# A change to a kernel

A Trainium2 kernel in raw Bass. Each change is traced through the code before it is run; then its result is given, and at the end why.

## The inputs

From the reference program:

~~~python
D_MODEL = 1024
BATCH = 1
SEQ = 256
DEPTH = 2
DEC_BATCH = 1
DEC_SEQ = 1024
PAST_LEN = 256
GRID_W = 64
N_ATTN_LAYERS = (DEPTH + 1) // 2
N_REC_LAYERS = DEPTH // 2
HY_WIDTH = D_MODEL // 2
HEAD_DIM = 64
ATTN_HEADS = (D_MODEL // 2) // HEAD_DIM
KV_HEADS = ATTN_HEADS // 4
KV_GROUP = ATTN_HEADS // KV_HEADS
Q_BLOCK = 128
ROPE_THETA = 10000.0
FILTER_BANDS = 16
FILTER_EMB = 2 * FILTER_BANDS + 1
FILTER_HIDDEN = 64
E_IN = 3 * HY_WIDTH + (ATTN_HEADS + 2 * KV_HEADS) * HEAD_DIM
REC_HEAD_DIM = 128
REC_HEADS = D_MODEL // REC_HEAD_DIM
REC_CHUNK = 32
N_EXPERTS = 16
EXPERT_HIDDEN = D_MODEL
CAPACITY_FACTOR = 2
EPS = 1e-6
HYENA_SLOW_DECAY = -math.log(1e-2) / 1.5
HYENA_FAST_DECAY = -math.log(1e-2) / 0.3
kernel_name = 'hybrid_diffusion_hyena_gqa_hgrn2_ec_step'
~~~

The reference program's inputs, by name, type and shape:

~~~text
x_prompt: float32 [1, 256, 1024]
x_sample: float32 [1, 1024, 1024]
cache_k: float32 [1, 1, 256, 2, 64]
cache_v: float32 [1, 1, 256, 2, 64]
state_rec: float32 [1, 1, 2, 8, 128, 128]
c: float32 [1, 1024]
c_ctx: float32 [1024]
mod_w: float32 [2, 1024, 6144]
mod_b: float32 [2, 6144]
norm_mix_g: float32 [2, 1024]
norm_ffn_g: float32 [2, 1024]
e_w_in: float32 [1, 1024, 2304]
e_conv_w: float32 [1, 3, 1536]
e_conv_b: float32 [1, 1536]
f_w1: float32 [1, 33, 64]
f_b1: float32 [1, 64]
f_freq: float32 [1, 64]
f_w2: float32 [1, 64, 64]
f_b2: float32 [1, 64]
f_w3: float32 [1, 64, 512]
f_decay: float32 [1, 512]
hy_bias: float32 [1, 512]
q_norm_g: float32 [1, 64]
k_norm_g: float32 [1, 64]
e_w_out: float32 [1, 1024, 1024]
r_w_in: float32 [1, 1024, 5120]
r_lb_logits: float32 [1, 2, 1024]
r_onorm_g: float32 [1, 1024]
r_w_out: float32 [1, 1024, 1024]
router_w: float32 [2, 1024, 16]
moe_w_gu: float32 [2, 16, 1024, 2048]
moe_w_down: float32 [2, 16, 1024, 1024]
final_norm_g: float32 [1024]
~~~

## The kernel

This version passes the check below. Parts that the changes do not touch are left out, as marked.

~~~python
import math
from contextlib import ExitStack
import numpy as np
import concourse.bass as bass
from concourse import mybir
F32 = mybir.dt.float32
U32 = mybir.dt.uint32
ALU = mybir.AluOpType
ACT = mybir.ActivationFunctionType
AX_X = mybir.AxisListType.X
P = 128
D = 1024
KD = D // P
LC, LL = 256, 1024
T = LC + LL
NT = T // P
CT = LC // P
DEPTH = 2
EPS = 1e-6
HW = D // 2
HD, NH, NKV = 64, 8, 2
PAST = 256
RH, RD = 8, 128
NE = 16
FH = D
CAP = [2 * LC // NE, 2 * LL // NE]
PIECES = [(0, 2, 0), (2, 4, 1), (6, 4, 1)]
SEQS = [(0, LC), (LC, LL)]
ROWS = {}
# ... lines 30 to 35 left out
class Count:
    def __init__(self, sem, start=0):
        self.sem, self.start, self.n = sem, start, 0
# ... lines 39 to 44 left out
    def link(self, eng, ins):
        self.give(ins)
        self.wait(eng)
def scope(nc, ctx, tag):
    sems = []
    def clear():
        if sems:
            nc.clear_and_free_semaphores(sems)
            nc.all_engine_barrier()
    ctx.callback(clear)
    def sb(name, shape, dt=F32):
        return ctx.enter_context(nc.sbuf_tensor(f"{tag}_{name}", shape, dt))
    def ps(name, shape, dt=F32):
        return ctx.enter_context(nc.psum_tensor(f"{tag}_{name}", shape, dt))
    def sem(name):
# ... lines 60 to 65 stand in the diff
KH = KD // 2
class LayerModulation:
    def __init__(self, nc, A, S, layer, w, psm, pst, sb, sem):
        self.nc, self.A, self.S, self.layer, self.w, self.psm, self.pst = nc, A, S, layer, w, psm, pst
        self.row, self.brow = sb("row", [P, MOD_G, 512]), sb("brow", [P, MOD_G, 512])
        self.bias_in, self.bias_zero, self.w_used, self.row_ready = sem("bias_in"), sem("bias_zero"), sem("w_used"), sem("row_ready")
        self.col_tr, self.tr_used, self.stored = sem("col_tr"), sem("tr_used"), sem("stored")
        self.w_in = [sem(f"mod_in{i}") for i in range(MOD_RING)]
# ... lines 74 to 146 left out
def modulation(nc, A, S, filt, room):
    with ExitStack() as ctx:
        sb, ps, sem = scope(nc, ctx, "mod")
# ... lines 150 to 155 left out
        block = ctx.enter_context(nc.Block())
        @block.sync
        def _(sp):
            n = 0
            for name, (at, rows) in ROWS.items():
                src = A[name]
                flat = {1: "(r p) -> r p", 2: "a (r p) -> (a r) p", 3: "a b (r p) -> (a b r) p"}[len(src.shape)]
                sp.dma_start(pack[at:at + rows, :], src.rearrange(flat, p=P)).then_inc(pack_in, 16)
                n += 16
            assert n == 16 * len(ROWS)
            sp.dma_start(S["ident"][:, :], A["k_ident"]).then_inc(pack_in, 16)
        filter_tensor, filter_scalar, filter_vector = hyena_filter(nc, A, filt, room, block, sb, ps, sem)
        @block.sync
        def _(sp):
            mod.load_weights(sp)
        @block.scalar
        def _(act):
            mod.load_bias(act)
            act.wait_ge(col_ready, 1)
            at = ROWS["c_ctx"][0]
            nc.scalar.activation(S["scond"][:, :, :].rearrange("p c k -> p (c k)"), S["vec"][:, at:at + 2 * KD],
                                 ACT.Silu).then_inc(cond_ready, 1)
            for part in range(4):
                filter_scalar(act, part)
            mod.store(act)
        @block.tensor
        def _(pe):
            pe.wait_ge(pack_in, 16 * (len(ROWS) + 1))
            nc.tensor.transpose(pst[:, 0:NROWS], pack[0:NROWS, :], S["ident"][0:NROWS, 0:NROWS]).then_inc(packed, 1)
            filter_tensor(pe, 0)
            pe.wait_ge(cond_ready, 1)
            for g in range(MOD_G):
                mod.multiply(pe, g)
                filter_tensor(pe, g + 1)
            mod.transpose(pe)
        @block.vector
        def _(dve):
            mod.zero(dve)
            dve.wait_ge(packed, 1)
            nc.vector.tensor_copy(S["vec"][:, :], pst[:, 0:NROWS]).then_inc(col_ready, 1)
            filter_vector(dve, 0)
            for g in range(MOD_G):
                mod.add_bias(dve, g)
# ... lines 199 to 205 stand in the diff
        junk = sb("junk", [P, 2, D])
        ssq, rstd = sb("ssq", [P, NT]), sb("rstd", [P, NT])
        NPS = 6
        pst = [ps(f"ps{i}", [P, 512]) for i in range(NPS)]
        x_in = [sem(f"x{t}") for t in range(NT)]
        squared, inverted, v_steps, rooted, scaled, tr, ev_a, ev_v = (sem(n) for n in (
            "squared inverted v rooted scaled tr ev_a ev_v").split())
        block = ctx.enter_context(nc.Block())
        units = [(t0, n, c, k) for t0, n, c in PIECES for k in range(KD)]
        groups = [(t0, n) for t0, n, _ in PIECES]
        @block.sync
# ... lines 217 to 222 stand in the diff
                for t in range(t0, t0 + n):
                    act.wait_ge(x_in[t], 16)
                    if t >= 2:
                        act.wait_ge(squared, t - 1)
                    nc.scalar.activation(junk[:, t % 2, :], x[:, t, :], ACT.Square,
                                         accum_out=ssq[:, t:t + 1]).then_inc(squared, 1)
                act.wait_ge(inverted, g + 1)
                nc.scalar.activation(rstd[:, t0:t0 + n], rstd[:, t0:t0 + n], ACT.Sqrt).then_inc(rooted, 1)
            for u, (t0, n, c, k) in enumerate(units):
                if u % 2 == 0:
                    act.wait_ge(tr, u + 1)
                    nc.scalar.activation(hnT[:, k, t0 * P:(t0 + n) * P], pst[u % NPS][:, 0:n * P], ACT.Identity,
                                         bias=S["modcol"][:, layer, shift, c, k:k + 1],
                                         scale=S["modcol"][:, layer, scale, c, k:k + 1]).then_inc(ev_a, 1)
# ... lines 237 to 253 left out
        def _(pe):
            for u, (t0, n, c, k) in enumerate(units):
                pe.wait_ge(scaled, t0 + n)
                if u >= NPS:
                    prev = u - NPS
                    pe.wait_ge(ev_v if prev % 2 else ev_a, prev // 2 + 1)
                for i in range(n):
# ... lines 261 to 277 stand in the diff
        ZAT = {0: 1, LC: LC + 3}
# ... lines 279 to 291 stand in the diff
                pe.wait_ge(u_ready, i + 1)
                for g, (t0, n, _) in enumerate(PIECES):
# ... lines 294 to 344 left out
                    r = nc.vector.tensor_scalar(out[:, o:o + ln], z[:, tile % NZ, a:a + ln], S["vec"][:, wc:wc + 1],
                                                S["vec"][:, bc:bc + 1], ALU.mult, ALU.add)
# ... lines 347 to 358 left out
def hyena_filter(nc, A, filt, room, block, sb, ps, sem):
# ... lines 360 to 374 left out
    loaded, v_steps, mm, sined, w_ready, h_mm, h_ready, a_ready, summed, ab, abs_ready = (
        sem("loaded"), sem("f_v"), sem("mm"), sem("sined"), sem("w_ready"), sem("h_mm"), sem("h_ready"),
        sem("a_ready"), sem("summed"), sem("ab"), sem("abs_ready"))
    LOADS = 9 * 16
    steps = Count(v_steps)
    @block.sync
    def _(sp):
        for dst, src in ((feats, A["k_feats"]), (w1, A["f_w1"][0]), (w2, A["f_w2"][0]), (w3, A["f_w3"][0]),
                         (offs, A["k_offsets"])):
            sp.dma_start(dst[:, :], src).then_inc(loaded, 16)
        for j, name in enumerate(("f_b1", "f_freq", "f_b2")):
            sp.dma_start(cols[:, j:j + 1], A[name][0].rearrange("(p a) -> p a", a=1)).then_inc(loaded, 16)
        sp.dma_start(decay[:, :], A["f_decay"].broadcast_to([P, HW])).then_inc(loaded, 16)
# ... lines 388 to 423 left out
    def vector(dve, part):
# ... lines 425 to 443 left out
        else:
# ... lines 445 to 448 left out
            for t in range(NT):
                nc.vector.tensor_tensor(filt[:, t, :], filt[:, t, :], rsum[:, 0 if t < CT else 1, :], ALU.mult)
    return tensor, scalar, vector
CONV = [
# ... lines 453 to 464 stand in the diff
        U, H = sb("U", [P, 2, 2, HW]), sb("H", [P, 2, 2, HW])
        cross = sb("cross", [P, 2, 2, HW])
# ... lines 467 to 493 stand in the diff
                c, f = units[n]
                t0, tt, fw = (0, 1, 96) if c == 0 else (CT, 4, P)
# ... lines 496 to 515 left out
            def inverse_c():
# ... lines 517 to 519 left out
                for ch in range(4):
                    for a in range(2):
                        for r in range(2):
                            at = (ch % 2) * 2 * P + a * P
# ... lines 524 to 555 left out
        def _(act):
            def evens(n, j, bank, done):
                fw = CONV[units[n][0]][1]
                act.wait_ge(done, n + 1)
                if n or j:
                    act.wait_ge(y_ready if j == 0 else split_u, n if j == 0 else n + 1)
                nc.scalar.activation(even[0:fw, :, :], bank[0:fw, 0, :, :], ACT.Copy).then_inc(copied, 1)
            for n in range(NUNIT):
                evens(n, 0, psu, u_mm)
                evens(n, 1, psh, h_mm)
        @block.vector
        def _(dve):
            steps = Count(v_steps)
            TT, STT = nc.vector.tensor_tensor, nc.vector.scalar_tensor_tensor
            def split(n, j, x, bank, done):
                fw = CONV[units[n][0]][1]
                dve.wait_ge(copied, 2 * n + j + 1)
                TT(x[0:fw, 0, :, :], even[0:fw, :, :], bank[0:fw, 1, :, :], ALU.add)
                TT(x[0:fw, 1, :, :], even[0:fw, :, :], bank[0:fw, 1, :, :], ALU.subtract).then_inc(done, 1)
# ... lines 575 to 589 left out
            def outputs(c, ch, a, src):
                o, ln = SEQS[c]
                at = ROWS["hy_bias"][0] + ch
# ... lines 593 to 595 left out
            for n in range(NUNIT):
# ... lines 597 to 599 left out
                if n == 1:
                    dve.wait_ge(c_mm, 1)
                    for ch in range(4):
                        for a in range(2):
                            at = (ch % 2) * 2 * P + a * P
# ... lines 605 to 611 left out
                    outputs(1, ch, a, (psu, psh)[a][:, ch // 2, ch % 2, :])
# ... lines 613 to 624 stand in the diff
        ck = sb("ck", [P, PAST // P, NKV, HD])
        ckd = sb("ckd", [P, PAST // P, NKV, 2, HD])
        ra, rb = sb("ra", [P, NHQ, 2, 2, 16]), sb("rb", [P, NHQ, 2, 2, 16])
        cos, sin = sb("cos", [P, LL // P, 2, 16]), sb("sin", [P, LL // P, 2, 16])
        gain = sb("gain", [P, 2, HD])
        ss = sb("ss", [P, NT, NHQ])
        psq = [ps(f"psq{i}", [P, 512]) for i in range(2)]
# ... lines 632 to 638 stand in the diff
            sem("tr"), sem("tr_used"), sem("c_dup"), sem("stored"), sem("kv_out"), sem("gains"))
# ... lines 640 to 647 stand in the diff
            sp.dma_start(gain[:, 1, :], A["k_norm_g"].broadcast_to([P, HD])).then_inc(loaded, 16)
            sp.dma_start(ck[:, :, :, :], A["cache_k"][0, 0].rearrange("(t p) g d -> p t g d", p=P)).then_inc(loaded, 16)
            sp.dma_start(v[:, CT:CT + PAST // P, :], A["cache_v"][0, 0].rearrange("(t p) g d -> p t (g d)", p=P)).then_inc(loaded, 16)
            for t in range(CT):
                sp.wait_ge(r_ready, t + 1)
                sp.dma_start(out_k[t * P:(t + 1) * P], z[:, t % 2, QW:]).then_inc(k_stored[t], 16)
# ... lines 654 to 660 left out
        def _(pe):
            def transposes(n, src_q, src_k):
# ... lines 663 to 670 left out
                m.then_inc(tr, 1)
            for t in range(NT + 1):
                if t < NT:
# ... lines 674 to 683 stand in the diff
                    m.then_inc(mm, 1)
# ... lines 685 to 722 left out
        def _(dve):
# ... lines 724 to 729 left out
            for t in range(NT):
# ... lines 731 to 756 left out
                if t >= 2:
# ... lines 758 to 767 stand in the diff
    groups = [[tl[g:g + 4] for g in range(0, len(tl), 4)] for tl in tiles]
    gfirst = [sum(len(g) for g in groups[:i]) for i in range(N + 1)]
# ... lines 770 to 777 stand in the diff
        t_ps = ps("t_ps", [P, 512])
        o_ps = ps("o_ps", [P, 512])
        qk, maxed, exped, normed, v_steps, tr, act_out, dve_out, pv, o_out = (
# ... lines 781 to 786 stand in the diff
                eng.wait_ge(act_out, n - d)
# ... lines 788 to 790 left out
        def _(pe):
# ... lines 792 to 807 left out
            def products(i, a0, a1):
# ... lines 809 to 858 left out
        def _(dve):
# ... lines 860 to 893 left out
            for i in range(N):
# ... lines 895 to 901 left out
                    normalise(i + 1, 1)
# ... lines 903 to 936 stand in the diff
                    sp.wait_ge(scaled, t - NB + 1)
                sp.dma_start(x[:, t % NB, :], x_in(t)).then_inc(x_ins[t % NB], 16)
        @block.gpsimd
        def _(pool):
            for t in range(NT):
                pool.wait_ge(scaled, t + 1)
                pool.dma_start(xn_dram[t * P:(t + 1) * P, :], xn[:, t % 2, :]).then_inc(xn_stored[t % 2], 16)
            for i in range(2):
                pool.wait_ge(xn_stored[i], 16 * len(range(i, NT, 2)))
        @block.tensor
        def _(pe):
            def transposes(t):
                pe.wait_ge(scaled, t + 1)
                if t:
                    pe.wait_ge(hn_out, t)
                for k in range(KD):
                    m = nc.tensor.transpose(pst[:, k * P:(k + 1) * P], xn[:, t % 2, k * P:(k + 1) * P], S["ident"][:, :])
                m.then_inc(tr, 1)
            for t in range(NT):
                if t >= NB:
                    pe.wait_ge(gated, t - NB + 1)
# ... lines 958 to 968 stand in the diff
            transposes(NT - 1)
        @block.vector
        def _(dve):
            steps = Count(v_steps)
            dve.wait_ge(g_in, 32)
# ... lines 974 to 1009 left out
SW = 256
def load_expert(sp, A, layer, w, w_in, j, e):
    if j < 8:
        jj, part = divmod(j, 2)
        c0 = part * FH + jj * SW
        src = A["moe_w_gu"][layer, e, :, c0:c0 + SW]
# ... lines 1016 to 1025 stand in the diff
        work = sb("work", [NE, T])
        top = sb("top", [NE, 2, max(CAP)])
        topi = sb("topi", [NE, 2, max(CAP)], U32)
        topf = sb("topf", [NE, 2, max(CAP)])
        lg = ps("lg", [P, 512])
# ... lines 1031 to 1038 stand in the diff
            ring = expert_w[:, :, :, :].rearrange("p j k n -> p (j k n)").rearrange("p (s j k n) -> p s j k n", s=MOD_RING, j=4, k=KH)
            mod = LayerModulation(nc, A, S, layer + 1, ring, pa, lg, sb, sem)
# ... lines 1041 to 1047 stand in the diff
                if mod and j % 4 == 0:
                    sp.wait_ge(mod.w_used, 4 * (MOD_RING + j // 4 + 1))
# ... lines 1050 to 1056 stand in the diff
                                         start=(k == 0), stop=(k == KD - 1), tile_position=(0, 32 * g))
            m.then_inc(mm, 1)
            pe.wait_ge(lt_out, 1)
            for g, (t0, n, _) in enumerate(PIECES):
# ... lines 1061 to 1087 left out
        def _(act):
            act.wait_ge(subbed, 1)
            nc.scalar.activation(aff[:, :, :], aff[:, :, :], ACT.Exp).then_inc(exped, 1)
            if mod:
                mod.load_bias(act)
                mod.store(act)
# ... lines 1094 to 1139 left out
def experts(nc, A, S, tag, layer, xn_dram, x_dram, idx, idx_four, gates, w, w_in, hnT):
    CP, CL = CAP
    CC = CP + CL
    NF = FH // P
    with ExitStack() as ctx:
        sb, ps, sem = scope(nc, ctx, tag)
# ... lines 1146 to 1154 left out
        xl_in, xc_in, gu_mm, silued, multiplied, tr, xT_out, ol_mm, oc_mm, ol_out, oc_out, l_added, c_added = (
            sem("xl_in"), sem("xc_in"), sem("gu_mm"), sem("silued"), sem("multiplied"), sem("tr"), sem("xT_out"),
            sem("ol_mm"), sem("oc_mm"), sem("ol_out"), sem("oc_out"), sem("l_added"), sem("c_added"))
        gate_in = sem("gate_in")
        block = ctx.enter_context(nc.Block())
        ring = hnT[:, :, :].rearrange("p k (s c) -> p k s c", c=CC)
# ... lines 1161 to 1324 left out
NZU = NT // 2
NP_STEPS = 3 * NZU + NT
def rec_order():
    def unit(h, d, ps, tail):
# ... lines 1329 to 1331 left out
        proj = lambda i: [((h, ("p", n - NP_STEPS)) if n >= NP_STEPS else (h + 1, ("p", n))) for n in ps[i] if n >= NP_STEPS or h + 1 < RH]
# ... lines 1333 to 1341 left out
        last = h == RH - 1
# ... lines 1343 to 1348 left out
    first = lambda *ns: [(0, ("p", n)) for n in ns]
# ... lines 1350 to 1352 left out
    for h in range(RH):
        ps0 = [[0], [1], [2], [3], [4, 5], [], [], [9, 10], [6, 7, 8]]
        if h == 0:
# ... lines 1356 to 1367 stand in the diff
        X, X8 = sb("X", [P, T]), sb("X8", [P, T])
        ring = sb("ring", [P, 5, T])
        Qi = sb("Qi", [P, 2, T])
        St = sb("St", [P, 2, NT, RD])
        kT = sb("kT", [P, NT, RD])
        AT = sb("AT", [P, NT, P])
# ... lines 1374 to 1383 left out
        lb = sb("lb", [P, 2, RH])
        oml = sb("oml", [P, 2, RH])
        lbt = sb("lbt", [P, 2, RH])
# ... lines 1387 to 1394 stand in the diff
             "z_mm z_out v lb_e lb_d q_clamped q_sig zc_clamped f_exp f_ready log_f x_ready tot_e pre exped "
             "post k_tr kT_out g_full g_free g_clamped g_sig o_out o_sq ms_ready rstd y_ready yT_ready fin_ready").split())
        a_steps = sem("a")
        block = ctx.enter_context(nc.Block())
# ... lines 1399 to 1413 left out
        @block.sync
        def _(sp):
# ... lines 1416 to 1439 stand in the diff
                i = NP_STEPS * h + n
                if n in (0, NZU, 2 * NZU):
                    pe.wait_ge(w_in[n // NZU], 16 * (h + 1))
                if n == 3 * NZU:
                    pe.wait_ge(w_in[3], 16 * (h + 1))
                    pe.wait_ge(w_in[4], 16 * (h + 1))
                if i >= 3:
                    pe.wait_ge(z_out, i - 2)
                for k in range(KD):
                    if n < 3 * NZU:
                        c0 = n % NZU * 2 * P
# ... lines 1451 to 1465 left out
            def step(h, tok):
# ... lines 1467 to 1500 left out
                    into_banks(h, "yT", lambda o, t: nc.tensor.transpose(o, y[:, t, :], S["ident"][:, :]))
# ... lines 1502 to 1587 left out
        def _(dve):
            steps = Count(v_steps)
            TT, TS, STT = nc.vector.tensor_tensor, nc.vector.tensor_scalar, nc.vector.scalar_tensor_tensor
# ... lines 1591 to 1625 left out
            def step(h, tok):
# ... lines 1627 to 1729 left out
                elif kind == "fin":
# ... lines 1731 to 1733 left out
                    for b, (t0, nt) in enumerate(BANKS):
# ... lines 1735 to 1739 left out
                        elif d == 1 and i == DK:
# ... lines 1741 to 1743 left out
                            last = TT(at, at, dtmp[:, 0:nt, :], ALU.add)
                        else:
                            j = {(0, L32): 0, (0, L16): 1, (0, L8): 2, (0, DK): 3, (1, L64): 4, (1, L32): 5, (1, L16): 6, (1, L8): 7}[(d, i)]
                            last = nc.vector.copy_predicated(at, maskb[:, j:j + 1, :].broadcast_to([P, nt, P]), src)
# ... lines 1748 to 1766 left out
                elif kind == "norm":
                    dve.wait_ge(o_sq, h + 1)
                    steps.link(dve, nc.vector.reduce_sum(ms[:, :], ring[:, 3, :].rearrange("p (t e) -> p t e", e=RD), AX_X))
                    TS(ms[:, :], ms[:, :], 1.0 / RD, EPS, ALU.mult, ALU.add).then_inc(ms_ready, 1)
                    g = zg[:, h % 2, :, :]
                    steps.link(dve, TT(g, g, y[:, :, :], ALU.mult))
                elif kind == "y":
                    dve.wait_ge(rstd, h + 1)
# ... lines 1775 to 1783 stand in the diff
                        dve.wait_ge(yT_ready, 3 * h + b + 1)
            at = ROWS["r_lb_logits"][0]
            logits = S["vec"][:, at:at + 2 * RH].rearrange("p (s h) -> p s h", s=2)
# ... lines 1787 to 1808 left out
def final_norm(nc, A, S, x_dram, out):
    with ExitStack() as ctx:
        sb, ps, sem = scope(nc, ctx, "fn")
# ... lines 1812 to 1815 left out
        x_in = [sem(f"x{t}") for t in range(NT)]
        g_in, squared, v_steps, inverted, rooted, ready, stored = (sem(n) for n in (
            "g_in squared v inverted rooted ready stored").split())
        block = ctx.enter_context(nc.Block())
        pairs = range(0, NT, 2)
        @block.sync
        def _(sp):
            for t in range(NT):
                sp.dma_start(x[:, t, :], x_dram[t * P:(t + 1) * P, :]).then_inc(x_in[t], 16)
                if t == 1:
                    sp.dma_start(gain[:, :], A["final_norm_g"].rearrange("(a d) -> a d", a=1).broadcast_to([P, D])).then_inc(g_in, 16)
            for t in range(NT):
                sp.wait_ge(ready, t + 1)
                sp.dma_start(out(t), x[:, t, :]).then_inc(stored, 16)
            sp.wait_ge(stored, 16 * NT)
        @block.scalar
        def _(act):
            for t0 in pairs:
                for t in (t0, t0 + 1):
                    act.wait_ge(x_in[t], 16)
                    if t >= 2:
                        act.wait_ge(squared, t - 1)
                    nc.scalar.activation(junk[:, t % 2, :], x[:, t, :], ACT.Square, accum_out=ssq[:, t:t + 1]).then_inc(squared, 1)
                act.wait_ge(inverted, t0 // 2 + 1)
                nc.scalar.activation(ssq[:, t0:t0 + 2], ssq[:, t0:t0 + 2], ACT.Sqrt).then_inc(rooted, 1)
        @block.vector
        def _(dve):
            steps = Count(v_steps)
            for t0 in pairs:
                dve.wait_ge(squared, t0 + 2)
                s = ssq[:, t0:t0 + 2]
                steps.link(dve, nc.vector.tensor_scalar(s, s, 1.0 / D, EPS, ALU.mult, ALU.add))
                nc.vector.reciprocal(s, s).then_inc(inverted, 1)
                dve.wait_ge(rooted, t0 // 2 + 1)
                if t0 == 0:
                    dve.wait_ge(g_in, 16)
                for t in (t0, t0 + 1):
                    nc.vector.scalar_tensor_tensor(x[:, t, :], x[:, t, :], ssq[:, t:t + 1], gain[:, :], ALU.mult, ALU.mult).then_inc(ready, 1)
def build_step(nc, A, O, W):
    def rows(t_dram):
        return lambda t: t_dram[t * P:(t + 1) * P, :]
# ... lines 1857 to 1886 stand in the diff
        def mixer(layer):
# ... lines 1888 to 1903 stand in the diff
    f32 = np.float32
    out = {"k_ident": np.eye(P, dtype=f32)}
    feats, offs = [], []
    for _, ln in SEQS:
# ... lines 1908 to 1914 left out
    for tag, (_, ln), (n, fw, nf) in (("c", SEQS[0], CONV[0]), ("l", SEQS[1], CONV[1])):
# ... lines 1916 to 1940 left out
_OUTS = [("y_prompt", (1, LC, D)), ("y_sample", (1, LL, D)), ("new_k", (1, 1, LC, NKV, HD)), ("new_v", (1, 1, LC, NKV, HD)),
         ("new_state", (1, 1, 2, RH, RD, RD))]
_SCRATCH = [("mod", (DEPTH, 2, 6 * D)), ("xm0", (T, D)), ("xm1", (T, D)), ("xn", (T, D)),
# ... lines 1944 to 1948 left out
    arrays, A = {}, {}
# ... lines 1950 to 1954 left out
        A[name] = nc.dram_tensor(f"in_{name}", a.shape, mybir.dt.from_np(a.dtype), kind="ExternalInput").ap()
    O = {name: nc.dram_tensor(f"out_{name}", shape, F32, kind="ExternalOutput").ap() for name, shape in _OUTS}
    W = {name: nc.dram_tensor(f"scratch_{name}", shape, F32, kind="Internal").ap() for name, shape in _SCRATCH}
# ... lines 1958 to 1960 left out
~~~

## The check

Each version is built for the chip and then run in the instruction-level simulator with its race detector on. The run must end, and the outputs must be finite and agree with the reference within bounds. A version can fail by a data race, a semaphore race, a deadlock, NaN or inf, wrong values, a read of memory that it has not written, or a refusal by the build. The simulator fills memory that was never written with NaN and refuses most reads of bytes that still belong to an earlier tile. The race detector takes semaphore waits and drains, with what follows from them, as order. Queue order serves between TensorE's matmuls and transposes, except in the row-tile case below; on another engine it does not order a compute instruction's write after an earlier compute instruction's read, whatever the distance. It also counts as data races, when nothing orders them, two engines on one PSUM bank and 32-partition quadrant, reads included; two matmuls from different row tiles of one tiling mode into one bank and quadrant; and two Pool instructions in which different Q7 cores both read or both write the same 16 partitions, the cores being counted from each operand's start partition. A wait on an engine's compute instruction covers its earlier compute instructions. Most reads of SBUF or PSUM bytes last written under another tensor's name are refused, padding included.

## Change 1, to the kernel above

~~~diff
--- before.py
+++ after.py
@@ -60,6 +60,13 @@
         sems.append(nc.alloc_semaphore(f"{tag}_{name}"))
         return sems[-1]
     return sb, ps, sem
+class Early:
+    def __init__(self, nc, sem, name, shape, offset, sems, dt=F32):
+        self.t = nc.alloc_sbuf_tensor_at(name, shape, dt, offset=offset)
+        self.loaded = [sem(f"{name}_in{i}") for i in range(sems)]
+SB_END = 229344
+EARLY = {"hin_w": SB_END - 40 * 1024, "cv_fwd": SB_END - 16 * 1024, "qkv_w": 141248 - 24 * 1024, "op0_w": SB_END - 32 * 1024,
+         "op0_gate": SB_END - 40 * 1024, "rt_w": 187 * 1024, "rec_w": SB_END - 20 * 1024, "op1_gate": SB_END - 28 * 1024}
 MOD_G = 3
 MOD_RING = 3
 MOD_SLOTS = 2 * MOD_G
@@ -199,7 +206,7 @@
                 filter_vector(dve, g + 1)
             dve.wait_ge(col_ready, 1)
             mod.columns(dve)
-def norm_transpose(nc, A, S, tag, x_dram, layer, shift, scale, hnT):
+def norm_transpose(nc, A, S, tag, x_dram, layer, shift, scale, hnT, next_loads):
     with ExitStack() as ctx:
         sb, ps, sem = scope(nc, ctx, tag)
         x = sb("x", [P, NT, D])
@@ -217,6 +224,7 @@
         def _(sp):
             for t in range(NT):
                 sp.dma_start(x[:, t, :], x_dram(t)).then_inc(x_in[t], 16)
+            next_loads(sp)
         @block.scalar
         def _(act):
             for g, (t0, n) in enumerate(groups):
@@ -261,17 +269,26 @@
                     m = nc.tensor.transpose(pst[u % NPS][:, i * P:(i + 1) * P], x[:, t0 + i, k * P:(k + 1) * P],
                                             S["ident"][:, :])
                 m.then_inc(tr, 1)
-def hyena_in(nc, A, S, hnT, x0, u, uT):
+def load_hyena_w(sp, A, early, i):
+    for part in range(3):
+        c0 = part * HW + i * P
+        sp.dma_start(early.t[:, i % 2, :, part, :],
+                     A["e_w_in"][0, :, c0:c0 + P].rearrange("(k p) n -> p k n", p=P)).then_inc(early.loaded[i % 2], 16)
+def load_conv_forward(sp, A, early, n):
+    if n == 0:
+        sp.dma_start(early.t[:, 0, 0, :, :, 0:96], A["k_fwd_c"].rearrange("p (a r f) -> p a r f", a=2, r=2)).then_inc(early.loaded[0], 16)
+    else:
+        sp.dma_start(early.t[:, n % 2, :, :, :, :].rearrange("p k a r f -> p (k a r f)"), A["k_fwd_l"][n - 1]).then_inc(early.loaded[n % 2], 16)
+def hyena_in(nc, A, S, hnT, x0, u, uT, early, fwd):
     NPS, NTR, NZ = 5, 3, 3
     with ExitStack() as ctx:
         sb, ps, sem = scope(nc, ctx, "hin")
-        w = sb("w", [P, 2, KD, 3, P])
+        w, w_in = early.t, early.loaded
         z = sb("z", [P, NZ, LC + 2 + LL + 2])
         x1 = sb("x1", [P, 2, T])
         hv = sb("hv", [P, 2, T])
         psm = [ps(f"psm{i}", [P, 512]) for i in range(NPS)]
         pst = [ps(f"pst{i}", [P, 512]) for i in range(NTR)]
-        w_in = [sem("w_in0"), sem("w_in1")]
         mm, z_ready, z_used, v_steps, u_ready, tr, tr_used, zeroed = (
             sem("mm"), sem("z_ready"), sem("z_used"), sem("v"), sem("u_ready"),
             sem("tr"), sem("tr_used"), sem("zeroed"))
@@ -279,13 +296,11 @@
         block = ctx.enter_context(nc.Block())
         @block.sync
         def _(sp):
-            for i in range(4):
-                if i >= 2:
-                    sp.wait_ge(mm, 9 * (i - 1))
-                for part in range(3):
-                    c0 = part * HW + i * P
-                    sp.dma_start(w[:, i % 2, :, part, :],
-                                 A["e_w_in"][0, :, c0:c0 + P].rearrange("(k p) n -> p k n", p=P)).then_inc(w_in[i % 2], 16)
+            for i in range(2, 4):
+                sp.wait_ge(mm, 9 * (i - 1))
+                load_hyena_w(sp, A, early, i)
+            for n in range(2):
+                load_conv_forward(sp, A, fwd, n)
         @block.tensor
         def _(pe):
             def transposes(i):
@@ -453,12 +468,12 @@
     (3 * LC // 2, 96, 1), (3 * LL // 2, 128, 3)]
 def span_tokens(tile):
     return slice(2 * P * (tile // 2) + tile % 2, 2 * P * (tile // 2 + 1), 2)
-def hyena_conv(nc, A, S, x0, u, uT, filt):
+def hyena_conv(nc, A, S, x0, u, uT, filt, early, qkv_w):
     units = [(0, 0)] + [(1, f) for f in range(CONV[1][2])]
     NUNIT = len(units)
     with ExitStack() as ctx:
         sb, ps, sem = scope(nc, ctx, "cv")
-        fwd = sb("fwd", [P, 2, 4, 2, 2, P])
+        fwd, f_in = early.t, early.loaded
         inv0, inv1 = sb("inv0", [P, 6, 512]), sb("inv1", [P, 4, 512])
         inv_c = inv1[0:96, 0, :].rearrange("p (a r m) -> p a r m", a=2, r=2)
         inv1_last = fwd[:, 0, 0:2, :, :, :].rearrange("p k a r f -> p (k a r f)").rearrange("p (j m) -> p j m", m=512)
@@ -467,27 +482,24 @@
         SD = sb("SD", [P, 3, 2, 2, HW])
         even = cross[:, 0, :, :]
         psu, psh = ps("psu", [P, 2, 2, 512]), ps("psh", [P, 2, 2, 512])
-        f_in = [sem(f"f_in{i}") for i in range(2)]
         ic_in, i0_in, i1_in, i2_in = sem("ic_in"), sem("i0_in"), sem("i1_in"), sem("i2_in")
         u_mm, h_mm, copied, split_u, split_h, v_steps, y_ready, c_mm, c_out, l_mm, l_out = (sem(n) for n in (
             "u_mm h_mm copied split_u split_h v y_ready c_mm c_out l_mm l_out").split())
         block = ctx.enter_context(nc.Block())
         @block.sync
         def _(sp):
-            for n, (c, f) in enumerate(units):
-                if n >= 2:
-                    sp.wait_ge(h_mm, n - 1)
-                if c == 0:
-                    sp.dma_start(fwd[:, n % 2, 0, :, :, 0:96], A["k_fwd_c"].rearrange("p (a r f) -> p a r f", a=2, r=2)).then_inc(f_in[n % 2], 16)
-                else:
-                    sp.dma_start(fwd[:, n % 2, :, :, :, :].rearrange("p k a r f -> p (k a r f)"), A["k_fwd_l"][f]).then_inc(f_in[n % 2], 16)
-                if n == 1:
-                    sp.dma_start(inv_c[:, :, :, :].rearrange("p a r m -> p (a r m)"), A["k_inv_c"]).then_inc(ic_in, 16)
+            sp.dma_start(inv_c[:, :, :, :].rearrange("p a r m -> p (a r m)"), A["k_inv_c"]).then_inc(ic_in, 16)
+            for n in range(2, NUNIT):
+                sp.wait_ge(h_mm, n - 1)
+                load_conv_forward(sp, A, early, n)
             sp.dma_start(inv0[:, :, :], A["k_inv_l"][0]).then_inc(i0_in, 16)
             sp.wait_ge(c_mm, 1)
             sp.dma_start(inv1[:, :, :], A["k_inv_l"][1, :, 0:4]).then_inc(i1_in, 16)
             sp.wait_ge(h_mm, NUNIT - 1)
             sp.dma_start(inv1_last, A["k_inv_l"][1, :, 4:6]).then_inc(i2_in, 16)
+            sp.wait_ge(u_mm, NUNIT)
+            for k in QKV_ORDER[0:6]:
+                load_qkv_w(sp, A, qkv_w, k)
         @block.tensor
         def _(pe):
             def forward(n, src, bank, phases):
@@ -613,12 +625,15 @@
 KT = NT + PAST // P
 def key_tile(t):
     return t if t < CT else t + PAST // P
-def qkv_in(nc, A, S, hnT, qT, kT, v, out_k, out_v):
+QKV_ORDER = [2, 3, 4, 5, 6, 7, 0, 1]
+def load_qkv_w(sp, A, early, k):
+    sp.dma_start(early.t[:, k, :], A["e_w_in"][0, k * P:(k + 1) * P, 3 * HW:]).then_inc(early.loaded[k], 16)
+def qkv_in(nc, A, S, hnT, qT, kT, v, out_k, out_v, early):
     QW, KW = NH * HD, NKV * HD
     NHQ = NH + NKV
     with ExitStack() as ctx:
         sb, ps, sem = scope(nc, ctx, "qkv")
-        w = sb("w", [P, KD, QW + 2 * KW])
+        w, w_in = early.t, early.loaded
         z = sb("z", [P, 2, QW + KW])
         sq = sb("sq", [P, 2, QW + KW])
         kd = sb("kd", [P, 2, NKV, 2, HD])
@@ -632,7 +647,6 @@
         pskv = [ps(f"pskv{i}", [P, 512]) for i in range(2)]
         ptq = [ps(f"ptq{i}", [P, 512]) for i in range(2)]
         ptk = [ps(f"ptk{i}", [P, 512]) for i in range(2)]
-        w_in = [sem(f"w_in{k}") for k in range(KD)]
         k_stored = [sem(f"k_stored{t}") for t in range(CT)]
         loaded, v_steps, mm, z_out, z_sq, inv, root, r_ready, tr, tr_used, c_dup, stored, kv_out, gains = (
             sem("loaded"), sem("v"), sem("mm"), sem("z_out"), sem("z_sq"), sem("inv"), sem("root"), sem("r_ready"),
@@ -640,8 +654,8 @@
         block = ctx.enter_context(nc.Block())
         @block.sync
         def _(sp):
-            for k in range(KD):
-                sp.dma_start(w[:, k, :], A["e_w_in"][0, k * P:(k + 1) * P, 3 * HW:]).then_inc(w_in[k], 16)
+            for k in QKV_ORDER[6:]:
+                load_qkv_w(sp, A, early, k)
             sp.dma_start(cos[:, :, :, :].rearrange("p t a f -> p t (a f)"), A["k_cos"]).then_inc(loaded, 16)
             sp.dma_start(sin[:, :, :, :].rearrange("p t a f -> p t (a f)"), A["k_sin"]).then_inc(loaded, 16)
             sp.dma_start(gain[:, 0, :], A["q_norm_g"].broadcast_to([P, HD])).then_inc(loaded, 16)
@@ -674,10 +688,10 @@
                     if t >= 2:
                         pe.wait_ge(z_out, t - 1)
                         pe.wait_ge(kv_out, t - 1)
-                    for k in range(KD):
+                    for k in QKV_ORDER:
                         if t == 0:
                             pe.wait_ge(w_in[k], 16)
-                        st = dict(start=(k == 0), stop=(k == KD - 1))
+                        st = dict(start=(k == QKV_ORDER[0]), stop=(k == QKV_ORDER[-1]))
                         x = hnT[:, k, t * P:(t + 1) * P]
                         nc.tensor.matmul(psq[t % 2][:, :], x, w[:, k, 0:QW], **st)
                         m = nc.tensor.matmul(pskv[t % 2][:, 0:2 * KW], x, w[:, k, QW:], **st)
@@ -758,10 +772,9 @@
                     dve.wait_ge(tr, t + 1)
                 nc.vector.tensor_copy(kd[:, t % 2, :, :, :], zt[:, QW:].rearrange("p (g a d) -> p g a d", g=NKV, a=1).broadcast_to([P, NKV, 2, HD])
                                       ).then_inc(r_ready, 1)
-def attention(nc, A, S, qT, kT, v, yT):
+def attention(nc, A, S, qT, kT, v, yT, p, pT, next_loads):
     pairs = [(pr, t, 0, CT) for pr in range(4) for t in range(CT)] + [(pr, t, CT, KT - CT) for pr in range(4) for t in range(CT, NT)]
     N = len(pairs)
-    KMAX = KT - CT
     chunks = [[(k, min(4, nk - k)) for k in range(0, nk, 4)] for _, _, _, nk in pairs]
     first = [sum(len(c) for c in chunks[:i]) for i in range(N + 1)]
     tiles = [[(r, a) for r in range(2) for a in range(nk)] for _, _, _, nk in pairs]
@@ -770,8 +783,6 @@
     by_dve = [g >= 3 for gr in groups for g in range(len(gr))]
     with ExitStack() as ctx:
         sb, ps, sem = scope(nc, ctx, "att")
-        p = sb("p", [P, 2, 2, KMAX * P])
-        pT = sb("pT", [P, 2, 2 * KMAX, P])
         top = sb("top", [P, 2 * N, 2])
         nmax, total = sb("nmax", [P, 2 * N]), sb("total", [P, 2 * N])
         s_ps = ps("s_ps", [P, 2, 3 * 512])
@@ -781,6 +792,9 @@
             sem("qk"), sem("maxed"), sem("exped"), sem("normed"), sem("v"), sem("tr"), sem("act_out"), sem("dve_out"),
             sem("pv"), sem("o_out"))
         block = ctx.enter_context(nc.Block())
+        @block.sync
+        def _(sp):
+            next_loads(sp)
         def copied(eng, n):
             d = sum(by_dve[:n])
             if n - d:
@@ -903,34 +917,34 @@
                 if i:
                     output(i - 1)
             output(N - 1)
-def out_proj_norm(nc, A, S, tag, w_dram, lhs, x_in, x_out, layer, hnT, xn_dram, lhs_dram=None):
+def load_out_w(sp, w, w_in, w_dram, ks):
+    for k in ks:
+        sp.dma_start(w(k), w_dram[k * P:(k + 1) * P, :]).then_inc(w_in[k], 16)
+def load_gate(sp, S, early, layer):
+    for c in range(2):
+        sp.dma_start(early.t[:, c, :], S["mod_dram"][layer, c:c + 1, 2 * D:3 * D].broadcast_to([P, D])).then_inc(early.loaded[0], 16)
+def load_router_w(sp, A, early, layer):
+    sp.dma_start(early.t[:, :, :], A["router_w"][layer].rearrange("(k p) e -> p k e", p=P)).then_inc(early.loaded[0], 16)
+def out_proj_norm(nc, A, S, tag, w, w_in, early_gate, lhs, lhs_in, x_in, x_out, layer, hnT, xn_dram, next_loads):
     NB = 3
     with ExitStack() as ctx:
         sb, ps, sem = scope(nc, ctx, tag)
-        w = sb("w", [P, KD, D])
-        gate = sb("gate", [P, 2, D])
+        gate, g_in = early_gate.t, early_gate.loaded[0]
         x = sb("x", [P, NB, D])
         xn = sb("xn", [P, 2, D])
         junk = sb("junk", [P, D])
         ssq, rstd = sb("ssq", [P, NT]), sb("rstd", [P, NT])
         psm = [ps(f"psm{i}", [P, D]) for i in range(NB)]
         pst = ps("pst", [P, D])
-        w_in = [sem(f"w_in{k}") for k in range(KD)]
-        l_in = [sem(f"l_in{k}") for k in range(KD)]
-        g_in, mm, products, gated, squared, v_steps, inverted, rooted, scaled, tr, hn_out = (sem(n) for n in (
-            "g_in mm products gated squared v inverted rooted scaled tr hn_out").split())
+        mm, products, gated, squared, v_steps, inverted, rooted, scaled, tr, hn_out = (sem(n) for n in (
+            "mm products gated squared v inverted rooted scaled tr hn_out").split())
         x_ins, stored = [sem(f"x_in{i}") for i in range(NB)], [sem(f"stored{i}") for i in range(NB)]
         xn_stored = [sem(f"xn_stored{i}") for i in range(2)]
         block = ctx.enter_context(nc.Block())
         mc = S["modcol"]
         @block.sync
         def _(sp):
-            for k in range(KD):
-                sp.dma_start(w[:, k, :], w_dram[k * P:(k + 1) * P, :]).then_inc(w_in[k], 16)
-                if lhs_dram is not None:
-                    sp.dma_start(lhs(k), lhs_dram[k]).then_inc(l_in[k], 16)
-            for c in range(2):
-                sp.dma_start(gate[:, c, :], S["mod_dram"][layer, c:c + 1, 2 * D:3 * D].broadcast_to([P, D])).then_inc(g_in, 16)
+            next_loads(sp)
             for t in range(NT):
                 if t >= NB:
                     sp.wait_ge(stored[t % NB], 16 * (t // NB))
@@ -958,11 +972,11 @@
                 for k in range(KD):
                     if t == 0:
                         pe.wait_ge(w_in[k], 16)
-                        if lhs_dram is not None:
-                            pe.wait_ge(l_in[k], 16)
+                        if lhs_in and k < len(lhs_in):
+                            pe.wait_ge(lhs_in[k], 16)
                     for h in range(2):
                         m = nc.tensor.matmul(psm[t % NB][:, h * 512:(h + 1) * 512], lhs(k)[:, t * P:(t + 1) * P],
-                                             w[:, k, h * 512:(h + 1) * 512], start=(k == 0), stop=(k == KD - 1))
+                                             w(k)[:, h * 512:(h + 1) * 512], start=(k == 0), stop=(k == KD - 1))
                 m.then_inc(mm, 1)
                 if t:
                     transposes(t - 1)
@@ -1016,10 +1030,10 @@
     else:
         src = A["moe_w_down"][layer, e, :, (j - 8) * SW:(j - 7) * SW]
     sp.dma_start(w[:, j, :, :], src.rearrange("(k p) n -> p k n", p=P)).then_inc(w_in[j], 16)
-def route(nc, A, S, tag, hnT, layer, idx, idx_four, gates, expert_w, expert_w_in, next_modulation=False):
+def route(nc, A, S, tag, hnT, layer, idx, idx_four, gates, early, expert_w, expert_w_in, next_modulation=False):
     with ExitStack() as ctx:
         sb, ps, sem = scope(nc, ctx, tag)
-        w = sb("w", [P, KD, NE])
+        w, w_in = early.t, early.loaded[0]
         lt = sb("lt", [P, 512])
         aff = sb("aff", [P, NT, NE])
         stat = sb("stat", [P, 2, NT])
@@ -1031,8 +1045,8 @@
         tok = ps("tok", [P, NT * NE])
         pa = [ps(f"pa{i}", [P, 512]) for i in range(3)]
         pt = ps("pt", [P, 4 * NE + NE // 4])
-        w_in, mm, lt_out, tr, v_steps, subbed, exped, aff_ready, back, copied, picked, tr2 = (
-            sem("w_in"), sem("mm"), sem("lt_out"), sem("tr"), sem("v"), sem("subbed"), sem("exped"), sem("aff_ready"),
+        mm, lt_out, tr, v_steps, subbed, exped, aff_ready, back, copied, picked, tr2 = (
+            sem("mm"), sem("lt_out"), sem("tr"), sem("v"), sem("subbed"), sem("exped"), sem("aff_ready"),
             sem("back"), sem("copied"), sem("picked"), sem("tr2"))
         mod = None
         if next_modulation:
@@ -1041,7 +1055,6 @@
         block = ctx.enter_context(nc.Block())
         @block.sync
         def _(sp):
-            sp.dma_start(w[:, :, :], A["router_w"][layer].rearrange("(k p) e -> p k e", p=P)).then_inc(w_in, 16)
             if mod:
                 mod.load_weights(sp)
             for j in range(8):
@@ -1050,7 +1063,7 @@
                 load_expert(sp, A, layer, expert_w, expert_w_in, j, 0)
         @block.tensor
         def _(pe):
-            pe.wait_ge(w_in, 16)
+            pe.wait_ge(w_in, 16 * (layer + 1))
             for k in range(KD):
                 for g, (t0, n, _) in enumerate(PIECES):
                     m = nc.tensor.matmul(lg[32 * g:32 * g + NE, 0:n * P], w[:, k, :], hnT[:, k, t0 * P:(t0 + n) * P],
@@ -1356,12 +1369,15 @@
             ps0[0:2] = [[NP_STEPS + n for n in range(18, 21)], [NP_STEPS + n for n in range(21, NP_STEPS)] + [0, 1]]
         o += unit(h, 0, ps0, None) + unit(h, 1, [[11], [12], [13], [14], [15, 16], [], []], [[17, 18], [19, 20, 21], [22, 23, 24]])
     return o
-def recurrence(nc, A, S, hnT, y_dram, out_state):
+def load_rec_w(sp, A, early, h, j):
+    part = (0, 2, 3, 1, 4)[j]
+    sp.dma_start(early.t[:, :, j, :], A["r_w_in"][0, :, part * D + h * RD:part * D + (h + 1) * RD]
+                 .rearrange("(k p) n -> p k n", p=P)).then_inc(early.loaded[j], 16)
+def recurrence(nc, A, S, hnT, y_dram, out_state, early, zc, yr_in, next_loads):
     with ExitStack() as ctx:
         sb, ps, sem = scope(nc, ctx, "rec")
         U8 = mybir.dt.uint8
-        w = sb("w", [P, KD, 5, RD])
-        zc = sb("zc", [P, 2, 3, T])
+        w, w_in = early.t, early.loaded
         zv = sb("zv", [P, 2, NT, RD])
         zg = sb("zg", [P, 2, NT, RD])
         kk = sb("kk", [P, T])
@@ -1387,8 +1403,7 @@
         pz = [ps(f"pz{i}", [P, 512]) for i in range(3)]
         pk = [ps(f"pk{i}", [P, 512]) for i in range(2)]
         pg = [ps(f"pg{i}", [P, 512]) for i in range(3)]
-        w_in, s0_in, consts, fin_out, y_out = (
-            [sem(f"w_in{j}") for j in range(5)], [sem("s0_in0"), sem("s0_in1")], sem("consts"), sem("fin_out"), sem("y_out"))
+        s0_in, consts, fin_out, y_out = [sem("s0_in0"), sem("s0_in1")], sem("consts"), sem("fin_out"), sem("y_out")
         (z_mm, z_out, v_steps, lb_e, lb_d, q_clamped, q_sig, zc_clamped, f_exp, f_ready, log_f, x_ready,
          tot_e, pre, exped, post, k_tr, kT_out, g_full, g_free, g_clamped, g_sig, o_out, o_sq, ms_ready, rstd, y_ready,
          yT_ready, fin_ready) = (sem(n) for n in (
@@ -1416,24 +1431,29 @@
             sp.dma_start(ring[:, 0, 0:8 * P], A["k_maskb"].rearrange("p m c -> p (m c)")).then_inc(consts, 16)
             sp.dma_start(maskf[:, :, :], A["k_maskf"]).then_inc(consts, 16)
             for h in range(RH):
-                for j, part in enumerate((0, 2, 3, 1, 4)):
-                    if h:
+                if h:
+                    for j in range(5):
                         sp.wait_ge(z_mm, NP_STEPS * (h - 1) + (NZU * (j + 1) if j < 3 else NP_STEPS))
-                    sp.dma_start(w[:, :, j, :], A["r_w_in"][0, :, part * D + h * RD:part * D + (h + 1) * RD]
-                                 .rearrange("(k p) n -> p k n", p=P)).then_inc(w_in[j], 16)
+                        load_rec_w(sp, A, early, h, j)
                 if h >= 2:
                     sp.wait_ge(g_free, 3 * use(h - 2, (1, INTER)) + 3)
                 sp.dma_start(s0[:, h % 2, :, :], A["state_rec"][0, 0, :, h].rearrange("s d e -> d s e")).then_inc(s0_in[h % 2], 16)
+            sp.wait_ge(z_mm, NP_STEPS * RH)
+            sp.wait_ge(yT_ready, 3 * (RH - 1))
+            next_loads(sp)
+            sp.wait_ge(y_out, 16 * (RH - 1))
+            for h in range(RH - 1):
+                sp.dma_start(hnT[:, h, :], y_dram[h]).then_inc(yr_in[h], 16)
         @block.gpsimd
         def _(pool):
             for h in range(RH):
                 for d in range(2):
                     pool.wait_ge(fin_ready, 2 * h + d + 1)
                     pool.dma_start(out_state[d, h], fin[:, d, :]).then_inc(fin_out, 16)
-                pool.wait_ge(yT_ready, 3 * (h + 1))
-                pool.dma_start(y_dram[h], ring[:, 1, :]).then_inc(y_out, 16)
+                if h + 1 < RH:
+                    pool.wait_ge(yT_ready, 3 * (h + 1))
+                    pool.dma_start(y_dram[h], ring[:, 1, :]).then_inc(y_out, 16)
             pool.wait_ge(fin_out, 32 * RH)
-            pool.wait_ge(y_out, 16 * RH)
         @block.tensor
         def _(pe):
             def project(h, n):
@@ -1775,9 +1795,10 @@
                     TT(y[:, :, :], zg[:, h % 2, :, :], wide(ms[:, :].rearrange("p (t a) -> p t a", a=1), RD), ALU.mult).then_inc(y_ready, 1)
                 elif kind == "fin_y":
                     at = ROWS["r_onorm_g"][0] + h
+                    dst = r1 if h + 1 < RH else hnT[:, h, :]
                     for b, (t0, nt) in enumerate(BANKS):
                         take(h, "yT", b)
-                        steps.link(dve, TS(r1[:, t0 * P:(t0 + nt) * P], pg[b][:, 0:nt * P], S["vec"][:, at:at + 1], None, ALU.mult))
+                        steps.link(dve, TS(dst[:, t0 * P:(t0 + nt) * P], pg[b][:, 0:nt * P], S["vec"][:, at:at + 1], None, ALU.mult))
                         nc.vector.tensor_copy(dtmp[:, 0, 2:3], tot8[:, 0, 0:1]).then_inc(g_free, 1)
                         dve.wait_ge(g_free, 3 * use(h, "yT") + b + 1)
                         nc.vector.tensor_copy(dtmp[:, 0, 3:4], tot8[:, 0, 0:1]).then_inc(yT_ready, 1)
@@ -1857,30 +1878,44 @@
     def x_tile(prompt, sample):
         return lambda t: (prompt[0, t * P:(t + 1) * P, :] if t < CT else sample[0, (t - CT) * P:(t - CT + 1) * P, :])
     with ExitStack() as ctx:
-        sb, _, _ = scope(nc, ctx, "step")
+        sb, _, sem = scope(nc, ctx, "step")
         S = {"ident": sb("ident", [P, P]), "vec": sb("vec", [P, NROWS]), "modcol": sb("modcol", [P, DEPTH, 6, 2, KD]),
              "scond": sb("scond", [P, 2, KD]), "mod_dram": W["mod"]}
         hnT = sb("hnT", [P, KD, T])
+        router_w = Early(nc, sem, "rt_w", [P, KD, NE], EARLY["rt_w"], 1)
         with ExitStack() as layer0:
             sb0, _, _ = scope(nc, layer0, "l0")
             filt = sb0("filt", [P, NT, HW])
             modulation(nc, A, S, filt, hnT)
             yh = sb0("yh", [P, 4, T])
-            with ExitStack() as proj:
-                sb1, _, _ = scope(nc, proj, "l0p")
-                norm_transpose(nc, A, S, "n0", x_tile(A["x_prompt"], A["x_sample"]), 0, 0, 1, hnT)
-                with ExitStack() as hy:
-                    sb2, _, _ = scope(nc, hy, "l0h")
-                    u, uT = sb2("u", [P, 4, T]), sb2("uT", [P, NT, HW])
-                    hyena_in(nc, A, S, hnT, yh, u, uT)
-                    hyena_conv(nc, A, S, yh, u, uT, filt)
+            hin_w = Early(nc, sem, "hin_w", [P, 2, KD, 3, P], EARLY["hin_w"], 2)
+            cv_fwd = Early(nc, sem, "cv_fwd", [P, 2, 4, 2, 2, P], EARLY["cv_fwd"], 2)
+            qkv_w = Early(nc, sem, "qkv_w", [P, KD, NH * HD + 2 * NKV * HD], EARLY["qkv_w"], KD)
+            op_w, gate = Early(nc, sem, "op0_w", [P, KD, D], EARLY["op0_w"], KD), Early(nc, sem, "op0_gate", [P, 2, D], EARLY["op0_gate"], 1)
+            ow = lambda k: op_w.t[:, k, :]
+            def load_hin(sp):
+                for i in range(2):
+                    load_hyena_w(sp, A, hin_w, i)
+            def load_op(sp):
+                load_out_w(sp, ow, op_w.loaded, A["e_w_out"][0], range(KD))
+                load_gate(sp, S, gate, 0)
+            norm_transpose(nc, A, S, "n0", x_tile(A["x_prompt"], A["x_sample"]), 0, 0, 1, hnT, load_hin)
+            with ExitStack() as hy:
+                sb2, _, _ = scope(nc, hy, "l0h")
+                u, uT = sb2("u", [P, 4, T]), sb2("uT", [P, NT, HW])
+                hyena_in(nc, A, S, hnT, yh, u, uT, hin_w, cv_fwd)
+                hyena_conv(nc, A, S, yh, u, uT, filt, cv_fwd, qkv_w)
+            ya = filt[:, :, :].rearrange("p t c -> p (t c)").rearrange("p (k t) -> p k t", k=4)
+            with ExitStack() as at:
+                sb1, _, _ = scope(nc, at, "l0a")
+                pp = [sb1("p", [P, 2, 2, (KT - CT) * P]), sb1("pT", [P, 2, 2 * (KT - CT), P])]
                 qT, kT, v = sb1("qT", [P, 4, T]), sb1("kT", [P, NKV, KT * P]), sb1("v", [P, KT, NKV * HD])
                 qkv_in(nc, A, S, hnT, qT, kT, v, O["new_k"].rearrange("b a t g d -> (b a t) (g d)"),
-                       O["new_v"].rearrange("b a t g d -> (b a t) (g d)"))
-                ya = filt[:, :, :].rearrange("p t c -> p (t c)").rearrange("p (k t) -> p k t", k=4)
-                attention(nc, A, S, qT, kT, v, ya)
-                out_proj_norm(nc, A, S, "op0", A["e_w_out"][0], lambda k: (yh if k < 4 else ya)[:, k % 4, :],
-                              x_tile(A["x_prompt"], A["x_sample"]), rows(W["xm0"]), 0, hnT, W["xn"])
+                       O["new_v"].rearrange("b a t g d -> (b a t) (g d)"), qkv_w)
+                attention(nc, A, S, qT, kT, v, ya, *pp, load_op)
+            out_proj_norm(nc, A, S, "op0", ow, op_w.loaded, gate, lambda k: (yh if k < 4 else ya)[:, k % 4, :], None,
+                          x_tile(A["x_prompt"], A["x_sample"]), rows(W["xm0"]), 0, hnT, W["xn"],
+                          lambda sp: load_router_w(sp, A, router_w, 0))
         idx = [sb("idx0", [CAP[0], NE], U32), sb("idx1", [CAP[1], NE], U32)]
         idx_four = sb("idx_four", [P, NE // 4], U32)
         gates = [sb("gates0", [CAP[0], NE]), sb("gates1", [CAP[1], NE])]
@@ -1888,16 +1923,29 @@
             with ExitStack() as mix:
                 sb1, _, sem1 = scope(nc, mix, f"mw{layer}")
                 w, w_in = sb1("w", [P, 12, KD, SW]), [sem1(f"w_in{j}") for j in range(12)]
-                route(nc, A, S, f"rt{layer}", hnT, layer, idx, idx_four, gates, w, w_in, next_modulation=layer + 1 < DEPTH)
+                route(nc, A, S, f"rt{layer}", hnT, layer, idx, idx_four, gates, router_w, w, w_in, next_modulation=layer + 1 < DEPTH)
                 experts(nc, A, S, f"moe{layer}", layer, W["xn"], W[f"xm{layer}"], idx, idx_four, gates, w, w_in, hnT)
         mixer(0)
-        norm_transpose(nc, A, S, "n2", rows(W["xm0"]), 1, 0, 1, hnT)
-        recurrence(nc, A, S, hnT, W["yr"], O["new_state"].rearrange("b r s h d e -> (b r s) h d e"))
-        with ExitStack() as layer1:
-            sb1, _, _ = scope(nc, layer1, "l1o")
-            yr = sb1("yr", [P, RH, T])
-            out_proj_norm(nc, A, S, "op1", A["r_w_out"][0], lambda k: yr[:, k, :], rows(W["xm0"]), rows(W["xm1"]), 1, hnT, W["xn"],
-                          W["yr"])
+        rec_w = Early(nc, sem, "rec_w", [P, KD, 5, RD], EARLY["rec_w"], 5)
+        def load_rec(sp):
+            for j in range(5):
+                load_rec_w(sp, A, rec_w, 0, j)
+        norm_transpose(nc, A, S, "n2", rows(W["xm0"]), 1, 0, 1, hnT, load_rec)
+        with ExitStack() as rec:
+            sb1, _, sem1 = scope(nc, rec, "l1")
+            zc = sb1("zc", [P, 2, 3, T])
+            yr_in = [sem1(f"yr_in{h}") for h in range(RH - 1)]
+            w_in = [sem1(f"op1_w_in{k}") for k in range(KD)]
+            gate = Early(nc, sem1, "op1_gate", [P, 2, D], EARLY["op1_gate"], 1)
+            first = zc[:, 0, :, :].rearrange("p a t -> p (a t)")
+            last = rec_w.t[:, :, :, :].rearrange("p k j n -> p (k j n)")
+            ow = lambda k: first[:, k * D:(k + 1) * D] if k < 3 else last[:, (k - 3) * D:(k - 2) * D]
+            def load_op(sp):
+                load_out_w(sp, ow, w_in, A["r_w_out"][0], range(KD))
+                load_gate(sp, S, gate, 1)
+            recurrence(nc, A, S, hnT, W["yr"], O["new_state"].rearrange("b r s h d e -> (b r s) h d e"), rec_w, zc, yr_in, load_op)
+            out_proj_norm(nc, A, S, "op1", ow, w_in, gate, lambda k: hnT[:, k, :], yr_in, rows(W["xm0"]), rows(W["xm1"]), 1, hnT,
+                          W["xn"], lambda sp: load_router_w(sp, A, router_w, 1))
         mixer(1)
         final_norm(nc, A, S, W["xm1"], x_tile(O["y_prompt"], O["y_sample"]))
 def constants():
~~~

### Trace

1. Hunks in order.
- `Early`: a tensor at a fixed offset plus its own semaphores; the `EARLY` table.
- `norm_transpose`: calls `next_loads(sp)` after its x loads.
- `hyena_in`: `w`, `w_in` become `early`; sync loads only i=2,3, then conv units 0,1.
- `hyena_conv`: `fwd`, `f_in` early; inv_c load first; six qkv weight slots loaded at the end.
- `qkv_in`: k order 2..7,0,1; `start`/`stop` follow it.
- `attention`: `p`, `pT` passed in; a sync block with `next_loads`.
- `out_proj_norm`: `w`, `gate`, `g_in` early; sync starts with `next_loads`; `lhs_in` waits.
- `route`: `w` early, wait `16 * (layer + 1)`.
- `recurrence`: `w` early, `zc` from outside, head 7 written straight to `hnT`, y rows reloaded into `hnT`, output weights loaded at its end.
- `build_step`: creates and places all of these.

2. Sizes in bytes per partition and ranges, with SB_END = 229344.
- hin_w: 2·8·3·128·4 = 24576, at 188384..212960.
- cv_fwd: 16384, at 212960..229344.
- qkv_w: 8·768·4 = 24576, at 116672..141248.
- op0_w: 32768, at 196576..229344.
- op0_gate: 2·1024·4 = 8192, at 188384..196576.
- rt_w: 8·16·4 = 512, at 191488..192000.
- rec_w: 20480, at 208864..229344.
- op1_gate: 8192, at 200672..208864.

3. Which ordinary tensors lie under qkv_w? u and uT take 20480 each, and p and pT take 2·2·1280·4 = 20480 each, 40960 per pair. Both pairs start after `yh`. The exact base depends on NROWS and the allocator's first address, which are not printed. If uT ends at 141248, it starts at 120768; slot k=2 starts at 116672+6144 = 122816, inside uT, while slots 0 and 1 reach into u. That agrees with loading only k=2..7 in the convolution, and gives a base after yh of 100288.

4. Is uT finished with when k=2..7 are loaded? `sp.wait_ge(u_mm, NUNIT)` follows all forward products on uT, and a wait on a PE increment covers its earlier instructions. Slots 0 and 1 load in `qkv_in`'s block, after the convolution scope has closed. The first accumulating matmul is k=2 with `start=(k == QKV_ORDER[0])`, and the last is k=1 with stop. Order and flags agree.

5. Space in the Hyena phase, from base 100288. n0: 40960 + 8192 ends near 149.5 KB, below 188384. hyena_in: from 141248, z 15408, x1 and hv 20480, so about 177.1 KB, below hin_w. hyena_conv: 141248 + 20480 (inv0, inv1) + 24576 (U, H, cross) + 24576 = 210880, below cv_fwd at 212960. Printed tensors leave 2080 bytes; any unprinted one cannot be counted.

6. Loads in that phase. hin i=0,1 go out in n0. For i=2 the wait is mm ≥ 9, for i=3 it is mm ≥ 18, as before. Conv units 0,1 fill slots 0,1 in `hyena_in`. With NUNIT = 4, n=2 waits h_mm ≥ 1 and n=3 waits ≥ 2, so each slot is drained first. inv1_last on slot 0 waits h_mm ≥ 3, after unit 2. Each semaphore receives the increments that it received before, and none is cleared in between.

7. Attention: base 100288 + 40960 + qT 20480 + kT 12288 + v 6144 = 180160. Then top 640 and nmax, total 320 each give 181440. op0_gate at 188384 and op0_w above it are free. `load_op` issues eight weight DMAs and two gate DMAs on sp; the gate's completion count reaches 32. No wait on the gate appears in attention's printed sync block.

8. op0: x 12288, xn 8192, junk 4096 lie far below. Its sync block begins with `next_loads(sp)`, here `load_router_w(sp, A, router_w, 0)`, writing `early.t` = rt_w at 191488..192000. Does that hit anything live? op0_gate covers 188384..196576. 191488 − 188384 = 3104, so the 512 router bytes fall on elements 776..903 of `gate[:, 0, :]`. Both offsets are absolute addresses, as the agreement in step 3 supports.

9. Can an order save it? The router DMA is issued with no wait in its block. The gate DMAs came from the same sp queue, but the Trainium skill's DMA page says that two DMAs through the same engine are not ordered and that only the completion semaphore gives order. The printed wait on the gate count is `dve.wait_ge(g_in, 32)` in op0's vector block, on another engine. A block boundary does not await the completion of the gate DMAs, which were issued on sp. So the gate write and the router write to the same bytes are unordered. DVE's read of `gate` at t = 0 also has no order with the router write, since nothing that DVE waits for before it follows the router load, and the router load waits for no DVE read. If the router data landed first, the gate would overwrite it; if last, the gate's columns 776..903 would hold router weights.

10. Would the build refuse the overlap? hin_w, cv_fwd, op0_w and op0_gate are all allocated by fixed offset in the same step scope and deliberately overlap (hin_w covers 188384..212960, op0_gate starts at 188384). A refusal of any overlap would defeat the whole table, so it is the less likely outcome, though the builder's rule is not shown.

11. Layer 1: rt_w at 191488 is below op1_gate at 200672 and rec_w at 208864, so it is disjoint. The route wait of 16·(layer+1) matches one DMA per layer. Output weights k<3 take 12288 of zc slot 0's 15360, and k=3..7 fill rec_w's 20480. They follow `z_mm` ≥ NP_STEPS·RH and `yT_ready` ≥ 21. Reloads of hnT rows 0..6 follow y_out ≥ 16·7, the full count, after all projections have read hnT; row 7 is written by DVE after head 7's transposes. zc's last readers are in lines left out.

12. Weighing: the collision of rt_w with op0_gate comes from fixed addresses and missing waits, so it holds on every schedule. It is met in op0, before route. A race on the write is met before a refused read of bytes under another name, which would be the next symptom. Forecast: the race detector reports a data race between the router weight load and the gate of op0.

Verdict before the run: it fails with a data race (chance of passing: 5 in 100).

### Result

The version failed with a data race.

~~~text
RaceCondition: Single-core race (core 0)
WRITE(rt_w_49) without proper synchronization with prior op WRITE(op0_gate_474) that updates step_op0_gate_in0 to 16, but this WRITE only waited on step_op0_gate_in0 >= 0 since its last clear or decrement (10 increments before that are not counted). Both are SDMA packets (numbered per (queue, engine) ring, over the whole run, in the order their producers registered them): prior is packets on HWDGE queue of SP (qSPDynamicHW) engines 0,1,2,3,4,5,6,7,8,9,10,11,12,13,14,15 (#99 on engine 0); current is packets on HWDGE queue of SP (qSPDynamicHW) engines 0,1,2,3,4,5,6,7,8,9,10,11,12,13,14,15 (#101  [cut]
Prior Instruction I-2482 :  SP DMACopy out=[dt.float32@op0_gate_474_set:[[2048, 128], [1, 1024]]] in=[dt.float32@scratch_mod_set+2048:[[0, 128], [1, 1024]]] queue=qSPDynamicHW mode=Copy oob_is_err=True cce_op=AluOpType.bypass single_packet=False ant_dge_precooked=True  update:S[step_op0_gate_in0]+=16
Current Instruction I-6333 :  SP DMACopy out=[dt.float32@rt_w_49_set:[[128, 128], [16, 8], [1, 16]]] in=[dt.float32@in_router_w_set:[[16, 128], [2048, 8], [1, 16]]] queue=qSPDynamicHW mode=Copy oob_is_err=True cce_op=AluOpType.bypass single_packet=False ant_dge_precooked=True  update:S[step_rt_w_in0]+=16
~~~

## Trying a fix

Steps 8 and 9 found this. `WRITE(rt_w_49)`, I-6333, lands on bytes of `WRITE(op0_gate_474)`, I-2482, without waiting for `step_op0_gate_in0` to reach 16. The table's `"rt_w": 187 * 1024` sets it off; a disjoint range ending at 188384 also spares the gate's readers.

~~~diff
--- before.py
+++ after.py
@@ -67,5 +67,5 @@
 SB_END = 229344
 EARLY = {"hin_w": SB_END - 40 * 1024, "cv_fwd": SB_END - 16 * 1024, "qkv_w": 141248 - 24 * 1024, "op0_w": SB_END - 32 * 1024,
-         "op0_gate": SB_END - 40 * 1024, "rt_w": 187 * 1024, "rec_w": SB_END - 20 * 1024, "op1_gate": SB_END - 28 * 1024}
+         "op0_gate": SB_END - 40 * 1024, "rt_w": SB_END - 40 * 1024 - 512, "rec_w": SB_END - 20 * 1024, "op1_gate": SB_END - 28 * 1024}
 MOD_G = 3
 MOD_RING = 3
~~~

The router weights now take 187872..188384, directly below op0_gate, so neither its writes nor its reads are touched. Route's printed tensors, with the modulation rows, end near 181184 and attention's near 181440, leaving over 6 KB. Unprinted tensors in LayerModulation could use some of that. Order in recurrence, with zc's last readers left out, could hide a second fault. A pass is the likelier outcome. Chance of passing: 85 in 100.

The patched version passed the check.

The run confirms that the disjoint range 187872..188384 cures the fault: the detector reports no race, and the check ends without a second fault. It does not bear on a chip, on which the patched version was not run. The patch adds no wait and gives up no early load. The forecast's doubts about `LayerModulation` and `zc` rested on left-out lines, and the pass shows no fault there.

## Why change 1 failed

The deciding rule comes from the Trainium skill's DMA page: one queue does not order the writes of two DMAs; a completion wait does. Before the change, the gate was a tensor of `out_proj_norm`'s own scope, and the router weights were loaded into route's own `w` in a later block, after the Vector engine's wait for the whole gate and its reads.

A chip could be harmed too (not run). Even with the writes in issue order, router weights can replace gate values that the Vector engine has yet to read, since nothing orders its reads before the router write. In the other order the gate destroys router weights.

The trace in hindsight. The trace's forecast of a data race was right, and steps 8 and 9 decided it. The run settles the doubt in step 10, since the build accepted the overlapping fixed offsets. It also bears out step 9 on the block boundary, which gave the later DMA no order after the earlier one. Step 3's base of 100288 was inferred from `141248` rather than summed, and step 11 left zc's last readers open in lines left out; the patched version's pass shows no fault at either. The second hazard, the Vector engine's gate reads against the router write, is absent from the patched version, where the ranges are disjoint.

To carry over. When a change places buffers at fixed offsets and loads them early, write out each byte range with its lifetime. For every overlapping pair, look for waits, direct or through other engines, that order the later load's issue after the earlier load's completion and after the last read of its data, even when both loads use one queue.
